# A change to a kernel

A Trainium2 kernel in raw Bass. Each change is traced through the code before it is run; then its result is given, and at the end why.

## The inputs

From the reference program:

~~~python
D_MODEL = 1024
BATCH = 1
SEQ = 1024
DEPTH = 1
N_MIXERS = 4
EPS = 1e-6
LN_EPS = 1e-5
CHUNK = 128
D_FF = 4 * D_MODEL
GM_WIDTH = 2 * D_MODEL
GM_GROUPS = 8
GM_GDIM = GM_WIDTH // GM_GROUPS
S5_WIDTH = D_MODEL
S5_GROUP = 16
S5_GROUPS = S5_WIDTH // S5_GROUP
S5_STATE = 64
S5_DT_MIN = 1e-3
S5_DT_MAX = 1e-1
RET_HEADS = max(4, D_MODEL // 256)
RET_DK = D_MODEL // RET_HEADS
RET_DV = 2 * RET_DK
RET_QD = RET_HEADS * RET_DK
RET_VD = RET_HEADS * RET_DV
ROPE_BASE = 10000.0
SC_WIDTH = D_MODEL
CONV_WIDTH = 3
kernel_name = "interleaved_hybrid_gmlp_s5_retnet_shortconv"
~~~

The reference program's inputs, by name, type and shape:

~~~text
x: float32 [1, 1024, 1024]
norm1_g: float32 [1, 1024]
norm2_g: float32 [1, 1024]
mlp_w1: float32 [1, 1024, 4096]
mlp_w2: float32 [1, 4096, 1024]
final_g: float32 [1024]
a_w_in: float32 [1, 1024, 4096]
a_ln_g: float32 [1, 2048]
a_ws: float32 [1, 8, 128, 128]
a_bs: float32 [1, 8, 128]
a_w_out: float32 [1, 2048, 1024]
b_w_in: float32 [0, 1024, 1024]
b_log_dt: float32 [0, 64]
b_a_re: float32 [0, 64, 64]
b_a_im: float32 [0, 64, 64]
b_b_re: float32 [0, 64, 64, 16]
b_b_im: float32 [0, 64, 64, 16]
b_c_re: float32 [0, 64, 16, 64]
b_c_im: float32 [0, 64, 16, 64]
b_d: float32 [0, 1024]
b_w_glu: float32 [0, 1024, 2048]
c_w_in: float32 [0, 1024, 6144]
c_gn_g: float32 [0, 2048]
c_w_out: float32 [0, 2048, 1024]
d_w_in: float32 [0, 1024, 3072]
d_conv_w: float32 [0, 3, 1, 1024]
d_w_out: float32 [0, 1024, 1024]
~~~

## The kernel

This version passes the check below. Parts that the changes do not touch are left out, as marked.

~~~python
from contextlib import ExitStack
import concourse.bass as bass
from concourse import mybir
F32 = mybir.dt.float32
F32R = mybir.dt.float32r
ALU = mybir.AluOpType
ACT = mybir.ActivationFunctionType
P = 128
T = 1024
D = 1024
W = 2 * D
F = 4 * D
GROUPS = 8
NB = 512
MT = T // P
KT = D // P
JT = W // P
BANKS = 8
QT = NB // P
WARM_UP = 4
EPS = 1e-6
LN_EPS = 1e-5
SINGLES = 8
DOUBLES = 3
SUMMED = [2, 3, 4, 5, 6, 7]
S_SINGLE = ["a11", "a12", "s2", "s1", "s3", "s4", "a22"]
S_DOUBLE = ["a11", "s1", "s2", "s4", "s3", "a12", "a22"]
COMBOS = ["a12", "s2", "s1", "s3", "s4", "a22"]
REGIONS = ["a11", "a12", "a22", "s2", "s3", "s4", "s1"]
OUT_ORDER = [0, 1, 2, 4, 3, 5, 6, 7]
READY = [(0, 1), (2, 4), (3, 5, 6), (7,)]
BLOCKS = ["c11", "c22", "c12", "c21"]
CHAIN_START = {0, 1, 3}
CHAIN_START_DOUBLE = {0, 1, 5}
def kind(n):
    return "v" if n < 2 else "u" if n < 4 else "hid"
def slot(n, pos):
    return 7 * n + pos + (7 if n >= 4 else 0)
def slot_double(d, pos):
    return 28 + pos if d == 0 else 63 + 7 * (d - 1) + pos
def unit(n, pos, k):
    return 4 * (7 * n + pos) + k + (56 if n >= 4 else 0)
def unit_double(d, pos, k):
    return (112 if d == 0 else 280 + 56 * (d - 1)) + 8 * pos + k
def done(u):
    return u + 2
def t_sum(n, i):
    return 4 * n + i + 1 + (8 if n >= 4 else 0)
def t_sum_double(d, i):
    return (16 if d == 0 else 40 + 8 * (d - 1)) + i + 1
def acted_count(n, blk, m):
    i = BLOCKS.index(blk)
    return (12 * n if n < 4 else 48 + 16 * (n - 4)) + 4 * i + m + 1
def relu_count(n, blk, m):
    return 12 * (n - 4) + 4 * BLOCKS.index(blk) + m + 1
def block_piece(n, blk, m):
    return 16 * n + 4 * BLOCKS.index(blk) + m + 1
def norm_count(n, blk, m):
    return 16 * (n - 2) + 4 * ["c11", "c12", "c22", "c21"].index(blk) + m + 1
def s_sum(n, i):
    return 4 * SUMMED.index(n) + (1 - i if n == 3 and i < 2 else i) + 1
def stored(s, n):
    return 16 * (SUMMED.index(n) + (0 if s in ("s1", "s2") and n > 3 else 1))
def places(n):
    odd = n in (1, 3, 4, 6)
    return {"b11": 2 if odd else 0, "b21": 3 if odd else 1, "b12": 0 if odd else 2, "b22": 1 if odd else 3}
def trunk(nc, x, norm1_g, norm2_g, mlp_w1, mlp_w2, final_g, a_w_in, a_ln_g, a_ws, a_bs, a_w_out, out):
# ... lines 68 to 74 left out
    with ExitStack() as ctx:
        def at(name, shape, offset, dt=F32):
            return nc.alloc_sbuf_tensor_at(name, shape, dt, offset=offset)
        def sem(name):
            return ctx.enter_context(nc.semaphore(name))
        BASE = 4224
        REGION = 16384
        HALF = 8192
# ... lines 83 to 87 left out
        def region(name):
            return BASE + REGION * REGIONS.index(name)
# ... lines 90 to 103 left out
        def view(offset, blocks):
            first = (offset - BASE) // 2048
            return memory[:, first:first + blocks, :]
# ... lines 107 to 128 left out
        def tiny(name, shape):
            size = 4
            for s in shape[1:]:
                size *= s
            t = at(name, shape, tiny_at[0])
            tiny_at[0] += (size + 31) // 32 * 32
            return t
# ... lines 136 to 158 left out
        ps = ctx.enter_context(nc.psum_tensor("banks", [P, BANKS, NB], F32))
        sums_dram = nc.dram_tensor("sums", [len(SUMMED), 7, P, QT * NB], F32).ap()
        v_dram = nc.dram_tensor("v_blocks", [2, 4, P, QT * NB], F32).ap()
        y_dram = nc.dram_tensor("y_blocks", [4, P, QT * NB], F32).ap()
        def sums_of(n, s):
            return sums_dram[SUMMED.index(n), REGIONS.index(s)].rearrange("p (k s) -> p k s", s=NB)
        def v_of(n, blk):
            return v_dram[n, BLOCKS.index(blk)].rearrange("p (k s) -> p k s", s=NB)
        def y_of(blk):
            return y_dram[BLOCKS.index(blk)].rearrange("p (k s) -> p k s", s=NB)
        def weight(n, b):
            kb, fb = int(b[1]) - 1, int(b[2]) - 1
            if n < 4:
                c = (W + D * n if n < 2 else D * (n - 2)) + NB * fb
                return w_in_v[:, 4 * kb:4 * kb + 4, c:c + NB]
            kb = 1 - kb
            c = D * (n - 4) + NB * fb
            return w1_v[:, 4 * kb:4 * kb + 4, c:c + NB]
        def weight_double(d, h, b):
            kb, fb = int(b[1]) - 1, int(b[2]) - 1
            source, first = (w_out_v, 8 * h) if d == 0 else (w2_v, 16 * (d - 1) + 8 * h)
            return source[:, first + 4 * kb:first + 4 * kb + 4, NB * fb:NB * (fb + 1)]
        def summed_of(d, h):
            return (2, 4, 6)[d] + h
# ... lines 183 to 238 left out
        def set_of(s):
            return range(4 * (s % 2), 4 * (s % 2) + 4)
        def chain_set(n):
            return set_of(slot(n, 0))
        def other_set(n):
            return set_of(slot(n, 1))
        def left_buffer(d, half):
            turn = half + (14 if d == 2 else 0)
            return turn % 3
        def left_index(d, half):
            b = left_buffer(d, half)
            if b == 2:
                return (region("a22") - BASE) // 2048
            return (q_at - BASE) // 2048 + 4 * ((0 if d == 0 else 2) + b)
        def right_index(pos):
            place = {0: "s2", 1: "s2", 2: "s1", 3: "s4", 4: "s3", 5: "s2", 6: "s1"}[pos]
            return (region(place) - BASE) // 2048
        def pair_entry(d, pos, k):
            return 4 if (d, pos, k) == (2, 6, 7) else (k + 2) % 4
        def left_first(d, pos, k):
            return left_buffer(d, 2 * pos + k // 4) == 2
        def pair_of(d, pos, k):
            i = left_index(d, 2 * pos + k // 4) + k % 4
            j = right_index(pos) + k
            i, j = min(i, j), max(i, j)
            return memory[:, i:j + 1:j - i, :]
        Y_FINAL = {"c12": 3, "c22": 4, "c11": 5, "c21": 6}
        def filled(eng, what, bank):
            eng.wait_ge(full[bank], fill[what, bank] + 1)
        def emptied(eng, what, bank):
            eng.wait_ge(drained[bank], fill[what, bank] + 1)
        def y_final(eng, blk):
            for bank in set_of(slot_double(0, Y_FINAL[blk])):
                emptied(eng, ("double", 0, Y_FINAL[blk]), bank)
        def combo_high_count(n, s):
            return (10 if n == 4 else 0) + 4 + COMBOS.index(s) + 1
        def combo_low_count(n, s):
            return (10 if n == 4 else 0) + 4 + COMBOS.index(s) + 1
        block = ctx.enter_context(nc.Block())
        @block.tensor
        def _(pe):
            def begin_fill(what, bank):
                fill[what, bank] = fills[bank]
                if fills[bank]:
                    pe.wait_ge(drained[bank], fills[bank])
                fills[bank] += 1
# ... lines 285 to 316 left out
            def double_unit(d, pos, k):
                pe.wait_ge(low_done, unit_double(d, pos, k) + 1)
                e = (k + 2) % 4
                left, right = (0, 1) if left_first(d, pos, k) else (1, 0)
                for m in range(4):
                    bank = set_of(slot_double(d, pos))[m]
                    if k == 0:
                        begin_fill(("double", d, pos), bank)
                    c = slice(m * P, (m + 1) * P)
                    products(bank, pair_high[e][:, left, c], pair_low[e][:, left, c],
                             pair_high[e][:, right, :], pair_low[e][:, right, :],
                             k == 0 and pos in CHAIN_START_DOUBLE, k == 7, m == 0)
            def last_units():
                for m in range(4):
                    bank = set_of(slot_double(2, 6))[m]
                    c = slice(m * P, (m + 1) * P)
                    for k in range(4, 8):
                        if m == 0:
                            pe.wait_ge(low_done, unit_double(2, 6, k) + 1)
                        e = pair_entry(2, 6, k)
                        left, right = (0, 1) if left_first(2, 6, k) else (1, 0)
                        products(bank, pair_high[e][:, left, c], pair_low[e][:, left, c],
                                 pair_high[e][:, right, :], pair_low[e][:, right, :], False, k == 7, m == 0)
            def mini(n, blk):
# ... lines 341 to 351 left out
            def warm(count):
                for _ in range(count):
                    nc.tensor.matmul(ps[:, 0, 0:P], ident[:, :], ident[:, :], start=True, stop=True)
# ... lines 355 to 433 left out
            double(0)
            for n in range(4, 8):
                single(n)
            double(1)
            double(2)
            last_units()
        @block.sync
        def _(sp):
            counts = {}
            def load(key, dst, src, signal, name):
                counts[name] = counts.get(name, 0) + 16
                landed[key] = (signal, counts[name])
                sp.dma_start(dst, src).then_inc(signal, 16)
            def load_weight(n, b):
                i = places(n)["b11" if b == "b21 again" else b]
                load((b, n), quarter[i][:, :, :], weight(n, b[0:3]), quarter_landed[i], f"quarter{i}")
            pair_place = {"b11": pair_b11, "b12": pair_b12, "b22": pair_b22, "b21": pair_b11}
            pair_sem = {"b11": "b11", "b12": "b12", "b22": "b22", "b21": "b11"}
            def load_pair(d, b):
                for h in range(2):
                    load((b, d, h), pair_place[b][:, 4 * h:4 * h + 4, :], weight_double(d, h, b),
                         pair_landed[pair_sem[b], h], f"pair_{pair_sem[b]}_{h}")
            def load_left(d, half):
                pos, h = half // 2, half % 2
                n = summed_of(d, h)
                s = S_DOUBLE[pos]
                b = left_buffer(d, half)
                dst = left3 if b == 2 else quarter[(0 if d == 0 else 2) + b]
                signal = left3_landed if b == 2 else quarter_landed[(0 if d == 0 else 2) + b]
                name = "left3" if b == 2 else f"quarter{(0 if d == 0 else 2) + b}"
                sp.wait_ge(sum_stored[s], stored(s, n))
                load(("left", d, half), dst[:, :, :], sums_of(n, s), signal, name)
            def left_freed(d, half):
                if half >= 3:
                    old = half - 3
                    sp.wait_ge(low_done, unit_double(d, old // 2, 4 * (old % 2) + 3) + 1)
                elif d == 2:
                    old = half + 11
                    sp.wait_ge(low_done, unit_double(1, old // 2, 4 * (old % 2) + 3) + 1)
                elif half == 2:
                    n = 3 if d == 0 else 7
                    filled(sp, ("product", n, 6), set_of(slot(n, 6))[3])
                else:
                    n = 3 if d == 0 else 7
                    sp.wait_ge(low_done, unit(n, 4 + half, 3) + 1)
            def store_sum(n, s, src):
                sp.dma_start(sums_of(n, s), src).then_inc(sum_stored[s], 16)
            def block_ready(n, blk):
                if kind(n) == "u":
                    sp.wait_ge(gated, block_piece(n - 2, blk, 3))
                elif kind(n) == "v" and blk == "c21":
                    for bank in chain_set(n):
                        emptied(sp, ("product", n, 6), bank)
                else:
                    sp.wait_ge(acted, acted_count(n, blk, 3))
            def store_block(n, blk):
                block_ready(n, blk)
                if kind(n) == "v":
                    sp.dma_start(v_of(n, blk), block_of[blk]).then_inc(v_stored[blk], 16)
                else:
                    store_sum(n, {"c11": "a11", "c22": "a22", "c12": "a12"}[blk], block_of[blk])
            def store_s(n, i):
                s, src = [("s3", spare[:, :, :]), ("s1", block_of["c21"]), ("s2", block_of["c22"]),
                          ("s4", block_of["c12"])][i]
                sp.wait_ge(s_summed, s_sum(n, i))
                store_sum(n, s, src)
            def load_v(n, blk):
                held = n - 2
                sp.wait_ge(v_stored[blk], 16 * (held + 1))
                if blk == "c12":
                    load(("v", n, blk), block_of["c21"], v_of(held, blk), v12_landed, "v12")
                else:
                    load(("v", n, blk), spare[:, :, :], v_of(held, blk), spare_landed, "spare")
            def previous_rest(n):
                if n >= 0 and kind(n) == "u":
                    store_block(n, "c22")
                    store_block(n, "c12")
                if n >= 0 and kind(n) == "v":
                    store_block(n, "c21")
            def single(n):
                prev = n - 1 if n != 4 else -1
                previous_rest(prev)
                if prev in SUMMED:
                    store_s(prev, 0)
                if prev in SUMMED:
                    store_s(prev, 1)
                    store_s(prev, 2)
                if kind(n) == "u":
                    if prev in SUMMED:
                        sp.wait_ge(sum_stored["s3"], 16 * (SUMMED.index(prev) + 1))
                    load_v(n, "c11")
                if prev in SUMMED:
                    store_s(prev, 3)
                if kind(n) == "u":
                    if prev in SUMMED:
                        sp.wait_ge(sum_stored["s1"], stored("s1", prev))
                    else:
                        sp.wait_ge(v_stored["c21"], 16 * (prev + 1))
                        sp.wait_ge(ln_counted, block_piece(prev, "c21", 3))
                    load_v(n, "c12")
                sp.wait_ge(low_done, unit(n, 3, 3) + 1)
                load_weight(n, "b21 again")
                if n in (3, 7):
                    filled(sp, ("product", n, 2), set_of(slot(n, 2))[3])
                    load_pair(0 if n == 3 else 1, "b11")
                if kind(n) == "v" or kind(n) == "hid":
                    store_block(n, "c11")
                if kind(n) == "u":
                    for bank in other_set(n):
                        filled(sp, ("mini", n, "c11"), bank)
                    load_v(n, "c22")
                    store_block(n, "c11")
                if n not in (3, 7):
                    sp.wait_ge(low_done, unit(n, 4, 3) + 1)
                    load_weight(n + 1, "b11")
                    sp.wait_ge(t_summed, t_sum(n, 3))
                    load_weight(n + 1, "b12")
                    sp.wait_ge(low_done, unit(n, 5, 3) + 1)
                    load_weight(n + 1, "b21")
                else:
                    d = 0 if n == 3 else 1
                    left_freed(d, 0)
                    load_left(d, 0)
                    filled(sp, ("product", n, 4), set_of(slot(n, 4))[3])
                    load_pair(d, "b12")
                    left_freed(d, 1)
                    load_left(d, 1)
                if kind(n) != "u":
                    store_block(n, "c22")
                if n not in (3, 7):
                    sp.wait_ge(low_done, unit(n, 6, 3) + 1)
                    load_weight(n + 1, "b22")
                else:
                    filled(sp, ("product", n, 5), set_of(slot(n, 5))[3])
                    load_pair(d, "b22")
                if kind(n) != "u":
                    store_block(n, "c12")
                if kind(n) == "u":
                    for bank in other_set(n):
                        filled(sp, ("mini", n, "c22"), bank)
                    load_v(n, "c21")
            def load_rows(d, blk):
                load(("rows", d, blk), block_of[blk],
                     {"c11": x_v[:, 0:4, 0:NB], "c12": x_v[:, 0:4, NB:], "c21": x_v[:, 4:8, 0:NB],
                      "c22": x_v[:, 4:8, NB:]}[blk] if d == 0 else y_of(blk), rows_landed[blk], f"rows_{blk}")
            def double(d):
                def left(half):
                    left_freed(d, half)
                    load_left(d, half)
                if d < 2:
                    n = 3 if d == 0 else 7
                    last = 16 * (SUMMED.index(n) + 1)
                    previous_rest(n)
                    left(2)
                    if d == 0:
                        left(4)
                    store_s(n, 0)
                    sp.wait_ge(sum_stored["a11"], last)
                    if d == 1:
                        sp.wait_ge(y_stored["c11"], 16)
                    load_rows(d, "c11")
                    if d == 1:
                        store_s(n, 1)
                        left(3)
                        left(4)
                    if d == 0:
                        for bank in chain_set(3):
                            filled(sp, ("mini", 3, "c21"), bank)
                        sp.dma_start(final_b[:, :], final_g.rearrange("(a d) -> a d", a=1).to_broadcast([P, D]))\
                          .then_inc(final_landed, 16)
                        sp.wait_ge(low_done, unit_double(0, 1, 7) + 1)
                        sp.wait_ge(t_summed, t_sum_double(0, 3))
                        load_pair(0, "b21")
                        left(6)
                    if d == 1:
                        store_s(n, 2)
                        left(5)
                        store_s(n, 3)
                    for blk, s in (("c22", "s2"), ("c21", "s1"), ("c12", "s4")):
                        if d == 0 and blk == "c12":
                            store_s(n, 3)
                        if d == 1 and blk == "c12":
                            left(6)
                        if d == 0 and blk != "c12":
                            sp.wait_ge(s_summed, s_sum(n, 2))
                        else:
                            sp.wait_ge(sum_stored[s], stored(s, n))
                        if d == 1:
                            sp.wait_ge(y_stored[blk], 16)
                        load_rows(d, blk)
                else:
                    left(2)
                    left(3)
                    left(4)
                    left(5)
                if d > 0:
                    sp.wait_ge(low_done, unit_double(d, 1, 7) + 1)
                    sp.wait_ge(t_summed, t_sum_double(d, 3))
                    load_pair(d, "b21")
                if d == 2:
                    left(6)
                if d == 0:
                    sp.wait_ge(t_summed, t_sum(3, 3))
                    load_weight(4, "b11")
                    sp.wait_ge(low_done, unit(3, 6, 3) + 1)
                    load_weight(4, "b21")
                for half in (7, 8):
                    left(half)
                if d == 1:
                    sp.wait_ge(low_done, unit_double(1, 3, 7) + 1)
                    sp.wait_ge(t_summed, t_sum_double(1, 5))
                    load_pair(2, "b22")
                for half in (9, 10):
                    left(half)
                if d == 1:
                    sp.wait_ge(low_done, unit_double(1, 4, 7) + 1)
                    load_pair(2, "b12")
                if d == 0:
                    y_final(sp, "c12")
                    sp.dma_start(y_of("c12"), block_of["c12"]).then_inc(y_stored["c12"], 16)
                for half in (11, 12):
                    left(half)
                if d == 1:
                    sp.wait_ge(low_done, unit_double(1, 5, 7) + 1)
                    load_pair(2, "b11")
                    left_freed(2, 0)
                    load_left(2, 0)
                left(13)
                if d == 1:
                    left_freed(2, 1)
                    load_left(2, 1)
                if d == 0:
                    y_final(sp, "c22")
                    sp.dma_start(y_of("c22"), block_of["c22"]).then_inc(y_stored["c22"], 16)
                    y_final(sp, "c11")
                    sp.dma_start(y_of("c11"), block_of["c11"]).then_inc(y_stored["c11"], 16)
                    sp.wait_ge(low_done, unit_double(0, 6, 3) + 1)
                    load_weight(4, "b12")
                    sp.wait_ge(low_done, unit_double(0, 6, 7) + 1)
                    load_weight(4, "b22")
                    y_final(sp, "c21")
                    sp.dma_start(y_of("c21"), block_of["c21"]).then_inc(y_stored["c21"], 16)
            for m in range(4):
                sp.dma_start(rows[:, m], x_v[:, m]).then_inc(x_landed[m], 16)
            sp.dma_start(quarter[0][:, 0:1, :], weight(0, "b11")[:, 0:1, :]).then_inc(first_landed, 16)
            load(("b11", 0), quarter[0][:, 1:4, :], weight(0, "b11")[:, 1:4, :], quarter_landed[0], "quarter0")
            for m in range(4, MT):
                sp.dma_start(rows[:, m], x_v[:, m]).then_inc(x_landed[m], 16)
            load_weight(0, "b21")
            load_weight(0, "b12")
            load_weight(0, "b22")
            sp.dma_start(ws_nat[:, :, :], ws_v).then_inc(ws_landed, 16)
            sp.dma_start(bias[:, :, :].rearrange("p g t -> p (g t)"),
                         a_bs.rearrange("a g t -> a (g t)").to_broadcast([P, GROUPS * P])).then_inc(bias_landed, 16)
            for n in range(4):
                single(n)
            double(0)
            for n in range(4, 8):
                single(n)
            double(1)
            double(2)
            for i, m in enumerate(OUT_ORDER[0:7]):
                sp.wait_ge(o_done, i + 1)
                sp.wait_ge(o_done_b, i + 1)
                sp.dma_start(out_v[:, m], rows[:, m]).then_inc(out_stored, 16)
            sp.wait_ge(o_done, MT)
            sp.dma_start(out_v[:, 7, 0:NB], rows[:, 7, 0:NB]).then_inc(out_stored, 16)
            sp.wait_ge(last_stored, 16)
            sp.wait_ge(out_stored, 16 * MT)
        @block.scalar
        def _(act):
            act.dma_start(gain_rows[0:KT, :], norm1_g.rearrange("a (k p) -> (a k) p", p=P)).then_inc(gains_landed, 16)
            act.dma_start(gain_rows[KT:2 * KT, :], norm2_g.rearrange("a (k p) -> (a k) p", p=P))\
               .then_inc(gains_landed, 16)
            act.dma_start(gain_rows[2 * KT:, :], a_ln_g.rearrange("a (k p) -> (a k) p", p=P)).then_inc(gains_landed, 16)
            def right_ready(n, pos):
                if pos in (0, 1, 5):
                    act.wait_ge(*landed[["b11", "b21", "", "", "", "b22"][pos], n])
                else:
                    act.wait_ge(t_summed, t_sum(n, {2: 1, 3: 0, 4: 2, 6: 3}[pos]))
            def right_place(n, pos):
                return quarter[places(n)[{0: "b11", 1: "b21", 2: "b21", 3: "b11", 4: "b12", 5: "b22", 6: "b21"}[pos]]]
            def split_high(n, pos, k):
                if pos == 7:
                    n, pos = n + 1, 0
                u = unit(n, pos, k)
                if u == 0:
                    act.wait_ge(first_landed, 16)
                else:
                    right_ready(n, pos)
                if n == 4 and pos == 0 and k < 2:
                    act.wait_ge(unit_begun, done(unit_double(0, 6, 6)))
                elif n == 4 and pos == 0:
                    filled(act, ("double", 0, 6), set_of(slot_double(0, 6))[3])
                elif u >= 4 and k < 3:
                    act.wait_ge(unit_begun, done(u - 4))
                elif u >= 4:
                    before = (n, pos - 1) if pos else (n - 1, 6)
                    filled(act, ("product", *before), set_of(slot(*before))[3])
                nc.scalar.activation(ring_high[k][:, :], right_place(n, pos)[:, k, :], ACT.Copy)\
                  .then_inc(high_done, 1)
            def split_pair_high(d, pos, k):
                if pos == 7:
                    d, pos = d + 1, 0
                u, h = unit_double(d, pos, k), k // 4
                if d == 0 and pos in (1, 2) and h == 1:
                    act.wait_ge(s_summed, s_sum(3, pos))
                else:
                    act.wait_ge(*landed["left", d, 2 * pos + h])
                if pos in (0, 3, 5):
                    act.wait_ge(*landed[["b11", "", "", "b22", "", "b21"][pos], d, h])
                else:
                    act.wait_ge(t_summed, t_sum_double(d, {1: 0, 2: 2, 4: 4, 6: 6}[pos] + h))
                j = 8 * pos + k
                last = 3 if d == 0 else 7
                if d < 2 and j < 2:
                    filled(act, ("product", last, 1), set_of(slot(last, 1))[3])
                elif d < 2 and j == 2:
                    act.wait_ge(unit_begun, done(u - 5))
                elif d < 2 and j == 3:
                    filled(act, ("product", last, 6), set_of(slot(last, 6))[3])
                elif (d, pos, k) == (2, 6, 7):
                    act.wait_ge(low_done, unit_double(2, 4, 7) + 1)
                elif k != 3:
                    act.wait_ge(unit_begun, done(u - 4))
                else:
                    before = (d, pos - 1) if pos else (d - 1, 6)
                    filled(act, ("double", *before), set_of(slot_double(*before))[3])
                nc.scalar.activation(pair_high[pair_entry(d, pos, k)][:, :, :], pair_of(d, pos, k), ACT.Copy)\
                  .then_inc(high_done, 1)
            def next_high(n, k):
                if n in (3, 7):
                    split_pair_high(0 if n == 3 else 1, 0, k)
                else:
                    split_high(n, 7, k)
            def evict_turned(n, blk, banks, steps=range(4)):
                dst = {"a11": raw_a11, "a12": raw_a12, "a21": raw_a21, "a22": raw_a22}[blk]
                kb = int(blk[2]) - 1
                if n == 4 and blk in ("a11", "a12"):
                    act.wait_ge(low_done, unit_double(0, 4 if blk == "a11" else 3, 7) + 1)
                for k in steps:
                    f = 4 * kb + k if n == 0 else 4 * (1 - kb) + k
                    gain = g1[:, f:f + 1] if n == 0 else g2[:, f:f + 1]
                    filled(act, ("turn", n, blk), banks[k])
                    nc.scalar.activation(dst[:, k, :], ps[:, banks[k], :], ACT.Copy, scale=gain)\
                      .then_inc(drained[banks[k]], 1)
            def first_high(k):
                filled(act, ("turn", 0, "a11"), 4 + k)
                nc.scalar.activation(high["a11"][:, k, :], ps[:, 4 + k, :], ACT.Copy, scale=g1[:, k:k + 1])\
                  .then_inc(combo_high, 1)
            def high_a11(n, banks):
                for k in range(4):
                    emptied(act, ("turn", n, "a11"), banks[k])
                    nc.scalar.activation(high["a11"][:, k, :], raw_a11[:, k, :], ACT.Copy).then_inc(combo_high, 1)
            def high_combo(n, s):
                if s == "a12":
                    for bank in set_of(1 if n == 0 else slot_double(0, 5)):
                        emptied(act, ("turn", n, s), bank)
                    if n == 4:
                        act.wait_ge(unit_begun, done(unit_double(0, 6, 5)))
                elif s == "a22":
                    for bank in set_of(1 if n == 0 else slot(4, 1)):
                        emptied(act, ("turn", n, s), bank)
                else:
                    act.wait_ge(combo_sum, (4 if n == 4 else 0) + {"s3": 3, "s2": 2, "s1": 3, "s4": 4}[s])
                nc.scalar.activation(high[s][:, :, :], raw_of[s][:, :, :], ACT.Copy).then_inc(combo_high, 1)
            def snap(n, i):
                pos, blk = [(0, "c11"), (2, "c12"), (3, "c22")][i]
                banks = set_of(slot(n, pos))
                if n in (1, 2):
                    act.wait_ge(v_stored[blk], 16 * n)
                    act.wait_ge(ln_counted, block_piece(n - 1, blk, 3))
                elif n == 4:
                    act.wait_ge(y_stored[blk], 16)
                elif n > 2:
                    act.wait_ge(s_summed, s_sum(n - 1, 0))
                    act.wait_ge(sum_stored[["a11", "s4", "s2"][i]], stored(["a11", "s4", "s2"][i], n - 1))
                for m in range(4):
                    filled(act, ("product", n, pos), banks[m])
                    nc.scalar.activation(block_of[blk][:, m, :], ps[:, banks[m], :], ACT.Copy)\
                      .then_inc(drained[banks[m]], 1)
            def finished(n, blk, m):
                pos = {"c11": 1, "c22": 4, "c12": 5, "c21": 6}[blk]
                bank = set_of(slot(n, pos))[m]
                if blk == "c21":
                    filled(act, ("product", n, pos), bank)
                    return ps[:, bank, :]
                emptied(act, ("product", n, pos), bank)
                return block_of[blk][:, m, :]
# ... lines 823 to 851 left out
            def normalise(n, blk):
                tb = int(blk[1]) - 1
                held = block_of["c21"] if blk == "c12" else spare
                act.wait_ge(*landed["v", n, blk])
                act.wait_ge(ln_step, MT + 3)
                for m in range(4):
                    c = slice(4 * tb + m, 4 * tb + m + 1)
                    nc.scalar.activation(held[:, m, :], held[:, m, :], ACT.Identity, bias=ln_shift[:, c],
                                         scale=ln_rstd[:, c]).then_inc(normed, 1)
            def square_rows(d, blk, sums, signal, steps=range(4)):
                tb, fb = int(blk[1]) - 1, int(blk[2]) - 1
                pos = Y_FINAL[blk]
                if blk == "c12":
                    act.wait_ge(sum_stored["s3"], 32 if d == 0 else 16 * len(SUMMED))
                for m in steps:
                    emptied(act, ("double", d, pos), set_of(slot_double(d, pos))[m])
                    nc.scalar.activation(spare[:, m, :], block_of[blk][:, m, :], ACT.Square,
                                         accum_out=sums[:, fb, 4 * tb + m:4 * tb + m + 1]).then_inc(signal, 1)
# ... lines 870 to 985 left out
            def square_x(m):
                act.wait_ge(x_landed[m], 16)
                nc.scalar.activation((junk_a if m < 4 else junk_b)[:, m % 4, :], rows[:, m, :], ACT.Square,
                                     accum_out=x_sq[:, m:m + 1]).then_inc(x_squared, 1)
            def root_x(m):
                act.wait_ge(x_squared, m + 1)
                nc.scalar.activation(x_rms[:, m:m + 1], x_sq[:, m:m + 1], ACT.Sqrt, bias=eps[:, :], scale=1.0 / D)\
                  .then_inc(x_rooted, 1)
# ... lines 994 to 1016 left out
            def finish_b(m):
                act.wait_ge(o_multiplied, m + 1)
                act.wait_ge(o_step, 3 if m < 4 else m)
                nc.scalar.activation(rows[:, m, NB:], rows[:, m, NB:], ACT.Copy, scale=o_rstd[:, m:m + 1])\
                  .then_inc(o_done_b, 1)
# ... lines 1022 to 1033 left out
        def _(dve):
            def scale_x(m):
                c = slice(m, m + 1)
                dve.wait_ge(x_rooted, m + 1)
                nc.vector.reciprocal(x_rstd[:, c], x_rms[:, c]).then_inc(x_inverted, 1)
                dve.wait_ge(x_inverted, m + 1)
                nc.vector.tensor_scalar(rows[:, m, 0:NB], rows[:, m, 0:NB], x_rstd[:, c], None, ALU.mult)\
                  .then_inc(x_scaled, 1)
            def right_place(n, pos):
                return quarter[places(n)[{0: "b11", 1: "b21", 2: "b21", 3: "b11", 4: "b12", 5: "b22", 6: "b21"}[pos]]]
            def split_low(n, pos, k):
                if pos == 7:
                    n, pos = n + 1, 0
                dve.wait_ge(high_done, unit(n, pos, k) + 1)
                nc.vector.tensor_tensor(ring_low[k][:, :], right_place(n, pos)[:, k, :],
                                        ring_high[k][:, :].bitcast(F32), ALU.subtract).then_inc(low_done, 1)
            def split_pair_low(d, pos, k):
                if pos == 7:
                    d, pos = d + 1, 0
                e = pair_entry(d, pos, k)
                dve.wait_ge(high_done, unit_double(d, pos, k) + 1)
                nc.vector.tensor_tensor(pair_low[e][:, :, :], pair_of(d, pos, k), pair_high[e][:, :, :].bitcast(F32),
                                        ALU.subtract).then_inc(low_done, 1)
            def next_low(n, k):
                if n in (3, 7):
                    split_pair_low(0 if n == 3 else 1, 0, k)
                else:
                    split_low(n, 7, k)
# ... lines 1062 to 1080 left out
            def sum_t_double(d, i, h):
                c = slice(4 * h, 4 * h + 4)
                if i == 0:
                    dve.wait_ge(*landed["b11", d, h])
                    dve.wait_ge(*landed["b12", d, h])
                    dve.wait_ge(low_done, unit_double(d, 0, 4 * h + 3) + 1)
                    args = pair_b11[:, c], pair_b12[:, c], pair_b11[:, c]
                elif i == 1:
                    dve.wait_ge(*landed["b22", d, h])
                    dve.wait_ge(t_summed, t_sum_double(d, h))
                    args = pair_t2[:, c], pair_b22[:, c], pair_b11[:, c]
                elif i == 2:
                    dve.wait_ge(t_summed, t_sum_double(d, h))
                    args = pair_b12[:, c], pair_b22[:, c], pair_b12[:, c]
                else:
                    dve.wait_ge(*landed["b21", d, h])
                    dve.wait_ge(low_done, unit_double(d, 2, 4 * h + 3) + 1)
                    args = pair_t2[:, c], pair_b11[:, c], pair_t2[:, c]
                nc.vector.tensor_tensor(*args, ALU.subtract).then_inc(t_summed, 1)
            def first_low(k):
                dve.wait_ge(combo_high, k + 1)
                nc.vector.scalar_tensor_tensor(out=low["a11"][:, k, :], in0=ps[:, 4 + k, :], scalar=g1[:, k:k + 1],
                                               in1=high["a11"][:, k, :].bitcast(F32), op0=ALU.mult, op1=ALU.subtract)\
                  .then_inc(combo_low, 1)
            def evict_turned(blk, k):
                dst, f = (raw_a11, k) if blk == "a11" else (raw_a12, 4 + k)
                filled(dve, ("turn", 0, blk), 4 + k)
                if blk == "a11":
                    dve.wait_ge(combo_low, k + 1)
                nc.vector.tensor_scalar(dst[:, k, :], ps[:, 4 + k, :], g1[:, f:f + 1], None, ALU.mult)\
                  .then_inc(drained[4 + k], 1)
            def low_a11(n, k):
                dve.wait_ge(combo_high, (10 if n == 4 else 0) + k + 1)
                nc.vector.tensor_tensor(low["a11"][:, k, :], raw_a11[:, k, :], high["a11"][:, k, :].bitcast(F32),
                                        ALU.subtract).then_inc(combo_low, 1)
            def low_combo(n, s):
                dve.wait_ge(combo_high, combo_high_count(n, s))
                nc.vector.tensor_tensor(low[s][:, :, :], raw_of[s][:, :, :], high[s][:, :, :].bitcast(F32),
                                        ALU.subtract).then_inc(combo_low, 1)
# ... lines 1120 to 1151 left out
            ADD_TO = ["c11", "c22", "c12", "c12", "c22", "c11", "c21"]
# ... lines 1153 to 1205 left out
            def gate(n, blk):
# ... lines 1207 to 1213 left out
                gate_product(n, blk, 3)
            def sum_s(n, i):
                last = SUMMED.index(n)
                c = block_of
                if i == 0:
                    if kind(n) == "u":
                        dve.wait_ge(gated, block_piece(n - 2, "c21", 3))
                    else:
                        dve.wait_ge(acted, acted_count(n, "c21", 3))
                    if last:
                        dve.wait_ge(sum_stored["s3"], 16 * last)
                    args = spare[:, :, :], c["c11"], c["c21"], ALU.subtract
                elif i == 1 and n == 3:
                    dve.wait_ge(gated, block_piece(1, "c21", 3))
                    dve.wait_ge(low_done, unit_double(0, 0, 3) + 1)
                    args = quarter[0][:, :, :], c["c21"], c["c22"], ALU.add
                elif i == 1:
                    args = c["c21"], c["c21"], c["c22"], ALU.add
                elif i == 2 and n == 3:
                    dve.wait_ge(low_done, unit_double(0, 1, 3) + 1)
                    dve.wait_ge(s_summed, s_sum(n, 0))
                    args = left3[:, :, :], c["c22"], spare[:, :, :], ALU.subtract
                elif i == 2:
                    dve.wait_ge(sum_stored["a22"], 16 * (last + 1))
                    dve.wait_ge(s_summed, s_sum(n, 0))
                    args = c["c22"], c["c22"], spare[:, :, :], ALU.subtract
                else:
                    dve.wait_ge(sum_stored["a12"], 16 * (last + 1))
                    dve.wait_ge(s_summed, s_sum(n, 2))
                    s2 = left3[:, :, :] if n == 3 else c["c22"]
                    args = c["c12"], c["c12"], s2, ALU.subtract
                nc.vector.tensor_tensor(*args).then_inc(s_summed, 1)
            def single(n):
                prev = n - 1 if n not in (0, 4) else -1
                summed = prev in SUMMED
                if n == 0:
                    low_combo(0, "a12")
                    sum_t(0, 0)
                    split_low(0, 1, 0)
                    split_low(0, 1, 1)
                    sum_combo(0, "s3")
                    split_low(0, 1, 2)
                    sum_combo(0, "s2")
                    split_low(0, 1, 3)
                elif n == 4:
                    add_rows(0, 6)
                    low_combo(4, "a12")
                    sum_t(4, 0)
                    split_low(4, 1, 0)
                    split_low(4, 1, 1)
                    sum_combo(4, "s2")
                    split_low(4, 1, 2)
                    split_low(4, 1, 3)
                else:
                    split_low(n, 1, 0)
                    sum_t(n, 0)
                    split_low(n, 1, 1)
                    if kind(prev) == "u":
                        gate(prev, "c21")
                    split_low(n, 1, 2)
                    split_low(n, 1, 3)
                sum_t(n, 1)
                split_low(n, 2, 0)
                if n in (0, 4):
                    low_combo(n, "s2")
                if summed:
                    sum_s(prev, 0)
                split_low(n, 2, 1)
                if n in (0, 4):
                    sum_combo(n, "s1")
                if summed:
                    sum_s(prev, 1)
                split_low(n, 2, 2)
                if summed:
                    sum_s(prev, 2)
                split_low(n, 2, 3)
                if n in (1, 2):
                    count_v(prev, "c21")
                if n == 2:
                    dve.wait_ge(ln_counted, 32)
                    for m in range(MT):
                        nc.vector.bn_aggr(ln_mv[:, m, :], ln_stats[:, m, :, :].rearrange("p a b -> p (a b)"))\
                          .then_inc(ln_step, 1)
                    dve.wait_ge(ln_step, MT)
                    nc.vector.tensor_scalar(ln_ve[:, :], ln_mv[:, :, 1], LN_EPS, None, ALU.add).then_inc(ln_step, 1)
                    dve.wait_ge(ln_rooted, 1)
                    nc.vector.reciprocal(ln_rstd[:, :], ln_std[:, :]).then_inc(ln_step, 1)
                    dve.wait_ge(ln_step, MT + 2)
                    nc.vector.scalar_tensor_tensor(out=ln_shift[:, :], in0=ln_mv[:, :, 0], scalar=-1.0,
                                                   in1=ln_rstd[:, :], op0=ALU.mult, op1=ALU.mult).then_inc(ln_step, 1)
                add_block(n, "c11")
                split_low(n, 3, 0)
                if n in (0, 4):
                    low_combo(n, "s1")
                split_low(n, 3, 1)
                if summed:
                    sum_s(prev, 3)
                split_low(n, 3, 2)
                sum_t(n, 2)
                split_low(n, 3, 3)
                if n == 1:
                    for i in range(2):
                        bank = other_set(1)[2 + i]
                        filled(dve, "ws", bank)
                        nc.vector.tensor_copy(ws_t[:, 4 * i:4 * i + 4, :],
                                              ps[:, bank, :].rearrange("p (g s) -> p g s", s=P))\
                          .then_inc(drained[bank], 1)
                if n == 2:
                    dve.wait_ge(bias_landed, 16)
                split_low(n, 4, 0)
                split_low(n, 4, 1)
                if n in (0, 4):
                    low_combo(n, "s3")
                    sum_combo(n, "s4")
                if n < 2:
                    count_v(n, "c11")
                split_low(n, 4, 2)
                split_low(n, 4, 3)
                split_low(n, 5, 0)
                split_low(n, 5, 1)
                if n in (0, 4):
                    low_combo(n, "s4")
                if kind(n) == "u":
                    gate(n, "c11")
                sum_t(n, 3)
                split_low(n, 5, 2)
                if kind(n) == "u":
                    for kept in (2, 3):
                        for bank in set_of(slot(n, kept)):
                            emptied(dve, ("product", n, kept), bank)
                    nc.vector.tensor_tensor(block_of["c12"], block_of["c12"], block_of["c22"], ALU.add)\
                      .then_inc(p5_added, 1)
                split_low(n, 5, 3)
                add_block(n, "c22")
                split_low(n, 6, 0)
                if n in (0, 4):
                    low_combo(n, "a22")
                split_low(n, 6, 1)
                split_low(n, 6, 2)
                split_low(n, 6, 3)
                add_block(n, "c12")
                next_low(n, 0)
                if n < 2:
                    count_v(n, "c22")
                next_low(n, 1)
                if kind(n) == "u":
                    gate(n, "c22")
                next_low(n, 2)
                if kind(n) == "u":
                    gate(n, "c12")
                next_low(n, 3)
                if n < 2:
                    count_v(n, "c12")
            def double(d):
                last = {0: 3, 1: 7}.get(d)
                if d == 0:
                    sum_t_double(d, 0, 0)
                    split_pair_low(d, 0, 4)
                    split_pair_low(d, 0, 5)
                    split_pair_low(d, 0, 6)
                    gate(3, "c21")
                    split_pair_low(d, 0, 7)
                    split_pair_low(d, 1, 0)
                    split_pair_low(d, 1, 1)
                    sum_t_double(d, 0, 1)
                    sum_s(3, 1)
                    split_pair_low(d, 1, 2)
                    split_pair_low(d, 1, 3)
                    sum_s(3, 0)
                elif d == 1:
                    sum_t_double(d, 0, 0)
                    split_pair_low(d, 0, 4)
                    sum_s(7, 0)
                    split_pair_low(d, 0, 5)
                    sum_s(7, 1)
                    split_pair_low(d, 0, 6)
                    split_pair_low(d, 0, 7)
                    sum_t_double(d, 0, 1)
                    split_pair_low(d, 1, 0)
                    split_pair_low(d, 1, 1)
                    sum_s(7, 2)
                    split_pair_low(d, 1, 2)
                    split_pair_low(d, 1, 3)
                    sum_s(7, 3)
                else:
                    add_rows(1, 6)
                    sum_t_double(d, 0, 0)
                    for k in range(4, 8):
                        split_pair_low(d, 0, k)
                    sum_t_double(d, 0, 1)
                    for k in range(4):
                        split_pair_low(d, 1, k)
                for pos in range(1, 7):
                    if d == 1 and pos == 1:
                        dve.wait_ge(y_squared, 16)
                        nc.vector.tensor_scalar(y_ms_a[:, :], y_sq[:, 1, :], 1.0 / D, EPS, ALU.mult, ALU.add)\
                          .then_inc(y_step, 1)
                        dve.wait_ge(y_step, 1)
                        nc.vector.scalar_tensor_tensor(out=y_ms[:, :], in0=y_sq[:, 0, :], scalar=1.0 / D,
                                                       in1=y_ms_a[:, :], op0=ALU.mult, op1=ALU.add).then_inc(y_step, 1)
                        dve.wait_ge(y_step, 2)
                        nc.vector.reciprocal(y_r2[:, :], y_ms[:, :]).then_inc(y_step, 1)
                        dve.wait_ge(y_step, 3)
                    late = d == 0 and pos < 3
                    if not late:
                        add_rows(d, pos - 1)
                    for k in range(4, 8):
                        split_pair_low(d, pos, k)
                        if d == 0 and pos == 1:
                            if k in (5, 6):
                                sum_t_double(0, 1, k - 5)
                        elif k < 6 and pos in (1, 2, 4):
                            sum_t_double(d, {1: 1, 2: 2, 4: 3}[pos], k - 4)
                        if (d, pos, k) == (0, 2, 5):
                            sum_s(3, 3)
                        if d == 0 and pos == 5:
                            low_a11(4, k - 4)
                        if d == 2 and pos == 6 and k == 5:
                            dve.wait_ge(o_squared, 8)
                            nc.vector.tensor_scalar(o_ms_a[:, :], o_sq[:, 1, :], 1.0 / D, EPS, ALU.mult, ALU.add)\
                              .then_inc(o_step, 1)
                            dve.wait_ge(final_landed, 16)
                    if late:
                        add_rows(d, pos - 1)
                    if pos == 6 and d == 0:
                        sum_combo(4, "s3")
                    for k in range(4):
                        if pos < 6 or d == 1:
                            split_pair_low(d, pos + 1, k)
                            if (d, pos, k) == (0, 1, 1):
                                sum_s(3, 2)
                        elif d == 0:
                            split_low(3, 7, k)
            def finish_first():
                dve.wait_ge(o_squared, 12)
                dve.wait_ge(o_step, 1)
                nc.vector.scalar_tensor_tensor(out=o_ms[:, :], in0=o_sq[:, 0, 0:4], scalar=1.0 / D,
                                               in1=o_ms_a[:, 0:4], op0=ALU.mult, op1=ALU.add).then_inc(o_step, 1)
                add_rows(2, 6, [0])
                dve.wait_ge(o_rooted, 1)
                nc.vector.reciprocal(o_rstd[:, 0:4], o_rms[:, 0:4]).then_inc(o_step, 1)
                dve.wait_ge(o_step, 3)
            def finish_a(m):
                nc.vector.scalar_tensor_tensor(out=rows[:, m, 0:NB], in0=rows[:, m, 0:NB], scalar=o_rstd[:, m:m + 1],
                                               in1=final_b[:, 0:NB], op0=ALU.mult, op1=ALU.mult).then_inc(o_done, 1)
            scale_x(0)
            filled(dve, "gains", 7)
            nc.vector.tensor_copy(gains[:, :], ps[:, 7, 0:2 * KT + JT]).then_inc(drained[7], 1)
            for m in range(1, 4):
                scale_x(m)
            emptied(dve, "gains", 7)
            split_low(0, 0, 0)
            first_low(0)
            first_low(1)
            evict_turned("a11", 0)
            split_low(0, 0, 1)
            first_low(2)
            evict_turned("a11", 1)
            evict_turned("a11", 2)
            first_low(3)
            evict_turned("a11", 3)
            split_low(0, 0, 2)
            scale_x(4)
            scale_x(5)
            evict_turned("a12", 0)
            evict_turned("a12", 1)
            scale_x(6)
            scale_x(7)
            split_low(0, 0, 3)
            for n in range(4):
                single(n)
            double(0)
            for n in range(4, 8):
                single(n)
            double(1)
            double(2)
            finish_first()
            for i, m in enumerate((4, 5, 6, 7)):
                for ready in READY[i][0:2] if i < 3 else ():
                    finish_a(ready)
                dve.wait_ge(o_rooted, m - 2)
                nc.vector.reciprocal(o_rstd[:, m:m + 1], o_rms[:, m:m + 1]).then_inc(o_step, 1)
                if i < 3:
                    add_rows(2, 6, [i + 1])
                dve.wait_ge(o_step, m)
                if i > 1:
                    finish_a(m)
        @block.gpsimd
        def _(pool):
            def scale_x_b(m):
                pool.wait_ge(x_inverted, m + 1)
                nc.gpsimd.tensor_scalar(rows[:, m, NB:], rows[:, m, NB:], x_rstd[:, m:m + 1], None, ALU.mult)\
                  .then_inc(x_scaled_b, 1)
            nc.gpsimd.memset(ident[:, :], 0.0).then_inc(ident_zero, 1)
            pool.wait_ge(ident_zero, 1)
            nc.gpsimd.affine_select(out=ident[:, :], in_=ident[:, :], compare_op=ALU.not_equal, fill=1.0,
                                    base=0, pattern=[[-1, P]], channel_multiplier=1).then_inc(ident_done, 1)
            nc.gpsimd.memset(eps[:, :], EPS).then_inc(eps_set, 1)
            for m in range(MT - 2):
                scale_x_b(m)
            pool.wait_ge(ws_landed, 16)
            nc.gpsimd.affine_select(out=ws_nat[:, :, :], in_=ws_nat[:, :, :], compare_op=ALU.is_ge, fill=0.0, base=0,
                                    pattern=[[0, GROUPS], [-1, P]], channel_multiplier=1).then_inc(ws_masked, 1)
            pool.wait_ge(final_landed, 16)
            for m in range(MT):
                pool.wait_ge(o_squared, m + 1)
                nc.gpsimd.tensor_tensor(rows[:, m, NB:], rows[:, m, NB:], final_b[:, NB:], ALU.mult)\
                  .then_inc(o_multiplied, 1)
_INS = ["x", "norm1_g", "norm2_g", "mlp_w1", "mlp_w2", "final_g", "a_w_in", "a_ln_g", "a_ws", "a_bs", "a_w_out"]
def kernel(**inputs):
    import numpy as _np
    import concourse.bacc as _bacc
    from concourse import mybir as _mybir
    from concourse.bass_utils import run_bass_kernel_spmd as _run
    nc = _bacc.Bacc("TRN2", target_bir_lowering=False, num_devices=1, dynamic_dma_scratch_size=4096)
    arrays, args = {}, []
    for name in _INS:
        a = _np.ascontiguousarray(inputs[name])
        arrays[f"in_{name}_dram"] = a
        args.append(nc.dram_tensor(f"in_{name}_dram", a.shape, _mybir.dt.from_np(a.dtype), kind="ExternalInput").ap())
    args.append(nc.dram_tensor("out_0_dram", (1, T, D), F32, kind="ExternalOutput").ap())
    trunk(nc, *args)
    r = _run(nc, [arrays], core_ids=[0])
    return r.results[0]["out_0_dram"]
~~~

## The check

Each version is built for the chip and then run in the instruction-level simulator with its race detector on. The run must end, and the outputs must be finite and agree with the reference within bounds. A version can fail by a data race, a semaphore race, a deadlock, NaN or inf, wrong values, a read of memory that it has not written, or a refusal by the build. The simulator fills memory that was never written with NaN and refuses most reads of bytes that still belong to an earlier tile.

## Change 1, to the kernel above

~~~diff
--- before.py
+++ after.py
@@ -612,6 +612,7 @@
                     for blk, s in (("c22", "s2"), ("c21", "s1"), ("c12", "s4")):
                         if d == 0 and blk == "c12":
                             store_s(n, 3)
+                            left(7)
                         if d == 1 and blk == "c12":
                             left(6)
                         if d == 0 and blk != "c12":
@@ -637,8 +638,9 @@
                     load_weight(4, "b11")
                     sp.wait_ge(low_done, unit(3, 6, 3) + 1)
                     load_weight(4, "b21")
-                for half in (7, 8):
-                    left(half)
+                if d > 0:
+                    left(7)
+                left(8)
                 if d == 1:
                     sp.wait_ge(low_done, unit_double(1, 3, 7) + 1)
                     sp.wait_ge(t_summed, t_sum_double(1, 5))
@@ -1424,8 +1426,6 @@
                                 sum_t_double(0, 1, k - 5)
                         elif k < 6 and pos in (1, 2, 4):
                             sum_t_double(d, {1: 1, 2: 2, 4: 3}[pos], k - 4)
-                        if (d, pos, k) == (0, 2, 5):
-                            sum_s(3, 3)
                         if d == 0 and pos == 5:
                             low_a11(4, k - 4)
                         if d == 2 and pos == 6 and k == 5:
@@ -1442,6 +1442,8 @@
                             split_pair_low(d, pos + 1, k)
                             if (d, pos, k) == (0, 1, 1):
                                 sum_s(3, 2)
+                            if (d, pos, k) == (0, 1, 2):
+                                sum_s(3, 3)
                         elif d == 0:
                             split_low(3, 7, k)
             def finish_first():
~~~

### Trace

1. Hunks in order.
 - SP, `double(0)`: in the `c12` trip `left(7)` is added after `store_s(n, 3)`. It touches `quarter[1]`, `quarter_landed[1]`, `low_done` and `sum_stored["s4"]`.
 - SP: `for half in (7, 8)` becomes `left(7)` only for d > 0, then `left(8)`.
 - DVE: `sum_s(3, 3)` after `split_pair_low(0, 2, 5)` is removed.
 - DVE: `sum_s(3, 3)` is added after `split_pair_low(0, 2, 2)`. It touches `c12`, `left3`, `s_summed` and `sum_stored["a12"]`.

2. Is half 7 loaded exactly once per d? For d = 0 the new call sits in the only trip with blk `c12`, and the later call is skipped. For d = 1 and 2, `if d > 0: left(7)` then `left(8)` repeats the old pair. One load each.

3. Which buffer, and is it free? `left_buffer(0, 7)` = 7 % 3 = 1, so `quarter[1]`. `left_freed` takes old = 4 and waits `low_done` >= 112 + 16 + 3 + 1 = 132, the low split of (0,2,3). Half 4 is read by units (0,2,0..3): the ACT high split, then the DVE low split, which waits `high_done`. PE reads `pair_high` and `pair_low`, not the quarter. The wait travels inside `left()`, so the earlier position is guarded by the same value.

4. Can the count of `quarter_landed[1]` be met by different loads? On `quarter1` the order stays half 1, 4, 7, 10, 13. The loads that half 7 overtakes are `load_weight(4, "b11")` and `"b21"`; `places(4)` puts them in quarters 2 and 3. It also overtakes `load_rows(0, "c12")`, on `rows_landed["c12"]`. Half 4's load had fully landed before its high splits could run, so `low_done` 132 implies no second DMA is in flight on that semaphore. The Trainium skill's DMA page warns about two DMAs in flight sharing one; that does not arise here.

5. Is the DRAM data written before half 7 reads it? Half 7 is pos 3, h 1: n = 3, s = `s4`. `load_left` waits `stored("s4", 3)` = 16 * 2 = 32. The n = 2 store gives 16, already awaited by `left(6)` through `stored("s4", 2)` = 16; the n = 3 store is issued later. Thus 32 is the completed n = 3 store, as the DMA page requires for dependent DMAs.

6. Does the moved `sum_s(3, 3)` keep its operands? It waits `sum_stored["a12"]` >= 32 and `s_summed` >= `s_sum(3, 2)` = 7. The DVE order is `sum_s(3,1)` → 5, `sum_s(3,0)` → 6, `sum_s(3,2)` after split (0,2,1) → 7, then `sum_s(3,3)` after split (0,2,2) → 8. The counts match `s_sum`. `left3` is the output of the 7th sum, fenced by that wait, so the same-engine read is not left to DRAIN.

7. Could `left3` be overwritten, or `c12` still be in use? `left(8)` reuses buffer 2. SP reaches it only after `store_s(3, 3)` has waited 8, so the read is over. `c12` is being stored as a12 until 32; the sum waits for that, and the store itself waited `gated` for the last c12 piece. `load_rows(0, "c12")` still follows `sum_stored["s4"]` >= 32. Both accesses remain ordered.

8. Can the DVE hang at the new place? The a12 store is issued by `previous_rest(3)` at the start of `double(0)`, after gates in `single(3)`. It needs nothing past split (0,2,2).

9. Can SP hang in `left(7)` waiting for 132, with `load_rows(0, "c12")` behind it? In the passing order, `store_s(3, 3)` waited for `s_summed` 8, produced after split (0,2,5). Everything split (0,2,3) needs was therefore already obtainable before SP issued anything later. SP's earlier order is unchanged: `left(4)`, rows c11, `b21`, `left(6)`, rows c22 and c21. The first printed c12 row use, `add_rows(0, 2)`, comes at pos 3, after (0,2,3). No cycle.

10. What did the sum overtake? Split (0,2,3), splits (0,2,4) and (0,2,5), and `sum_t_double(0, 2, 0)`, which rewrites `pair_b12` and whose inputs are pair tiles. None writes `c12` or `left3`. ACT's half 5 reads `left3` only, alongside another read. Addresses of `block_of` are left out and their aliasing is not guessed. `add_rows(0, 0)` works on `c11`; its body is also left out.

11. The riskiest access is the earlier write of `quarter[1]`, closed by `sp.wait_ge(low_done, unit_double(d, old // 2, 4 * (old % 2) + 3) + 1)`. The earlier in-place sum on `c12` is closed by its a12 wait. No fault was found, so the forecast is a pass.

Verdict before the run: it passes the check (chance of passing: 93 in 100).

### Result

The version passed the check. It also gave the right result on a Trainium2 chip.

## Why change 1 passed

A near version deadlocked:

~~~text
DeadlockException: Deadlock detected!
simulate(): machine quiescent with 48 timeline(s) still parked — deadlock:
  core 0 I-10681: parked on SemWait { wait: SyncWait { sync_type: semaphore, id: 191, ant_name: Some("o_squared"), wait_mode: sem_ge_imm, wait_value: Some(1), wait_reg: None }, receive_overhead_ns: 35 }
  core 0 I-2378: parked on SemWait { wait: SyncWait { sync_type: semaphore, id: 164, ant_name: Some("low_done"), wait_mode: sem_ge_imm, wait_value: Some(141), wait_reg: None }, receive_overhead_ns: 29 }
[cut]
~~~

From that version to this one:

~~~diff
--- before.py
+++ after.py
@@ -612,6 +612,6 @@
                     for blk, s in (("c22", "s2"), ("c21", "s1"), ("c12", "s4")):
                         if d == 0 and blk == "c12":
+                            store_s(n, 3)
                             left(7)
-                            store_s(n, 3)
                         if d == 1 and blk == "c12":
                             left(6)
@@ -1427,6 +1427,4 @@
                         elif k < 6 and pos in (1, 2, 4):
                             sum_t_double(d, {1: 1, 2: 2, 4: 3}[pos], k - 4)
-                        if (d, pos, k) == (0, 2, 5):
-                            sum_s(3, 3)
                         if d == 0 and pos == 5:
                             low_a11(4, k - 4)
@@ -1445,4 +1443,6 @@
                             if (d, pos, k) == (0, 1, 1):
                                 sum_s(3, 2)
+                            if (d, pos, k) == (0, 1, 2):
+                                sum_s(3, 3)
                         elif d == 0:
                             split_low(3, 7, k)
~~~

Half 7 is the second half of position 3, so it reads `s4` of n = 3. In `load_left` the line `sp.wait_ge(sum_stored[s], stored(s, n))` waits for 16 * (1 + 1) = 32. The increment from 16 to 32 comes only from `store_s(n, 3)`, issued by SP itself. The easiest break is therefore to put that wait ahead of its own store. In this version `store_s(n, 3)` stands directly before `left(7)`.

The near version had them reversed. SP would park at 32 with the store behind it, so half 7 never loads. The high split of unit (0,3,4) waits for that load, and its low split waits for the high split. `low_done` would then stay below 112 + 24 + 4 + 1 = 141. The message shows a park at 141; by the printed formulas this is likely `double_unit` on the tensor queue. The `o_squared` >= 1 park is gpsimd, far downstream. The SP park itself is not in the printed part of the message.

The rule comes from the code: one queue runs its waits and DMA starts in program order. Moving `sum_s(3, 3)` earlier is sound, but not needed against this deadlock: the 132 wait needs only split (0,2,3), which precedes the sum's old place too.

The trace in hindsight. The forecast was right. Step 5 came nearest: it found the 32 and its source, but did not say that SP must issue that store before it waits. Step 9 tested an SP hang only at 132, not at 32. Step 11 named the `quarter[1]` write as riskiest; the near run points to the `s4` wait.

Step 10 is false in its list, "Splits (0,2,3), splits (0,2,4) and (0,2,5), and `sum_t_double(0, 2, 0)`": the old place also followed `sum_t_double(0, 2, 1)`, since k = 5 meets `k < 6`. That call writes `pair_b12` too, so the conclusion stands.

Steps 7 and 10 rest partly on the left-out `block_of` addresses and `add_rows` body; the pass settles those doubts for the simulator, and the chip result was also right.

To carry over. When a DMA load that waits on a store's semaphore is moved earlier on the same queue, check that the store giving the awaited value is issued before the wait, and that what the store itself waits for does not depend on that load.
